# A change to a kernel

A Trainium2 kernel in raw Bass. Each change is traced through the code before it is run; then its result is given, and at the end why.

## The inputs

From the reference program:

~~~python
D_MODEL = 1024
BATCH = 1
SEQ = 256
DEPTH = 1
ATT_HEADS = 8
ATT_HEAD_DIM = 64
ATT_WIDTH = ATT_HEADS * ATT_HEAD_DIM
MOBA_BLOCK = 256
MOBA_TOPK = 3
MOBA_QBLOCK = 16
ROPE_THETA = 10000.0
HGRN_HEADS = 4
HGRN_KEY_DIM = 128
HGRN_VAL_DIM = 128
HGRN_FDIM = HGRN_HEADS * HGRN_KEY_DIM
HGRN_VDIM = HGRN_HEADS * HGRN_VAL_DIM
HGRN_CHUNK = 64
N_EXPERTS = 32
TOP_K = 4
D_EXPERT = 1024
SWIGLU_LIMIT = 7.0
SWIGLU_ALPHA = 1.702
MOE_BLOCK = 128
RMS_EPS = 1e-6
NEG = -1e30
IN_WIDTHS = [ATT_WIDTH, ATT_WIDTH, ATT_WIDTH,
             HGRN_FDIM, HGRN_FDIM, HGRN_VDIM, HGRN_VDIM,
             D_MODEL, D_MODEL]
D_IN = sum(IN_WIDTHS)
IN_SPLITS = list(np.cumsum(IN_WIDTHS)[:-1].tolist())
kernel_name = 'hybrid_moba_hgrn2_moe_block'
_drawn_inputs = setup_inputs
def setup_inputs(seed: int = 0) -> dict:
    key = jax.random.key(seed)
    ks = jax.random.split(key, 16)
    f32 = jnp.float32
    nrm = lambda k, shape, s: jax.random.normal(k, shape, f32) * s
    return {
        'x': jax.random.normal(ks[0], (BATCH, SEQ, D_MODEL), f32),
        'norm1_w': 1.0 + nrm(ks[1], (DEPTH, D_MODEL), 0.02),
        'w_in': nrm(ks[2], (DEPTH, D_MODEL, D_IN), D_MODEL ** -0.5),
        'moba_up': nrm(ks[3], (DEPTH, ATT_WIDTH, D_MODEL), ATT_WIDTH ** -0.5),
        'hgrn_lb_logits': nrm(ks[4], (DEPTH + 1, HGRN_FDIM), 0.1),
        'hgrn_norm_w': 1.0 + nrm(ks[5], (DEPTH, HGRN_VDIM), 0.02),
        'hgrn_up': nrm(ks[6], (DEPTH, HGRN_VDIM, D_MODEL), HGRN_VDIM ** -0.5),
        'w_out': nrm(ks[7], (DEPTH, D_MODEL, D_MODEL), D_MODEL ** -0.5),
        'norm2_w': 1.0 + nrm(ks[8], (DEPTH, D_MODEL), 0.02),
        'router_w': nrm(ks[9], (DEPTH, D_MODEL, N_EXPERTS), D_MODEL ** -0.5),
        'router_b': nrm(ks[10], (DEPTH, N_EXPERTS), 0.01),
        'w_gate_up': nrm(ks[11], (DEPTH, N_EXPERTS, D_MODEL, 2 * D_EXPERT), D_MODEL ** -0.5),
        'b_gate_up': nrm(ks[12], (DEPTH, N_EXPERTS, 2 * D_EXPERT), 0.01),
        'w_down': nrm(ks[13], (DEPTH, N_EXPERTS, D_EXPERT, D_MODEL), D_EXPERT ** -0.5),
        'b_down': nrm(ks[14], (DEPTH, N_EXPERTS, D_MODEL), 0.01),
        'final_norm_w': 1.0 + nrm(ks[15], (D_MODEL,), 0.02),
    }
def setup_inputs(seed=0):
    import zlib
    import numpy as np
    out = dict(_drawn_inputs(seed))
    spreads = {}
    factors = {'hgrn_lb_logits': 3.13,
     'hgrn_norm_w': 2.697,
     'b_gate_up': 8.0,
     'b_down': 8.0,
     'final_norm_w': 2.867}
    for name, (base, spread) in spreads.items():
        noise = np.random.default_rng([zlib.crc32(name.encode()), seed]).standard_normal(out[name].shape)
        drawn = base * np.exp(spread * noise) if base else spread * noise
        out[name] = __import__('jax').numpy.asarray(drawn.astype(out[name].dtype))
    for name, factor in factors.items():
        out[name] = (out[name] * factor).astype(out[name].dtype)
    return out
~~~

## The kernel

This version passes the check below. Parts that the changes do not touch are left out, as marked.

~~~python
import concourse.bass as bass
from concourse import mybir
from contextlib import ExitStack
F32 = mybir.dt.float32
F32R = mybir.dt.float32r
I32 = mybir.dt.int32
ALU = mybir.AluOpType
ACT = mybir.ActivationFunctionType
AX = mybir.AxisListType
P = 128
T = 256
TT = T // P
D = 1024
KD = D // P
HEADS, DH = 8, 64
GH, GK = 4, 128
CHUNK = 64
E = 32
TOPK = 4
CAP = 64
ROUNDS = T // CAP
DE = 1024
LIMIT, ALPHA = 7.0, 1.702
EPS = 1e-6
NEG = -1e30
BANKS = 8
SLOTS = 8
SCALE = DH ** -0.5
GROUP = 512
RING = 3
QA, KA, VA, QB, FB, IB, GB, GA0, GA1, GB0, GB1 = range(11)
LEVELS = [6, 5, 4, 3, 2, 1, 0]
NMASK = 7
DIAG = 6
LOADS = [FB, QB, QA, KA, VA, IB, GB, GA0, GA1, GB0, GB1, "mu", "hu", "wo0", "wo1"]
GATES = [("g0", GB, 0), ("g1", GB, 1)] + [(f"ga{j}", GA0 + j // 2, j % 2) for j in range(4)] + \
    [(f"gb{j}", GB0 + j // 2, j % 2) for j in range(4)]
PIECES = [(FB, 1, "dve", ("C", 0), None), (QB, 0, "dve", ("C", 1), None), (QB, 1, "dve", ("C", 0), "f1")] + \
    [(QA, j, "dve", ("A", j), None) for j in range(2)] + [(KA, j, "pool", ("B", j), None) for j in range(2)] + \
    [(VA, j, "dve", ("A", j), "qa1") for j in range(2)] + [(IB, j, "pool", ("B", j), "ka1") for j in range(2)] + \
    [(what, j, "dve", ("A", j), "va1" if n < 2 else GATES[n - 2][0]) for n, (_, what, j) in enumerate(GATES)] + \
    [("mu", j, "pool", ("Q", j), f"gb{2 + j // 2}") for j in range(4)] + \
    [("hu", j, "dve", ("Q", j), f"mu{j}") for j in range(4)] + \
    [("wo1", j, "dve", ("A", j), f"hu{2 * j + 1}") for j in range(2)]
AT_PIECE = {(p[0], p[1]): n for n, p in enumerate(PIECES)}
def lo_done(what, j):
    n = AT_PIECE[what, j]
    who = PIECES[n][2]
    return who, sum(1 for p in PIECES[:n + 1] if p[2] == who)
def bank_units():
    u = [("rows", "dve")] + [(f"xT{tt}{j}", "dve") for tt in range(TT) for j in range(2)]
    u += [("f0", "act"), ("f1", "act"), ("q0", "dve"), ("q1", "dve")]
    u += [("qa0", "act"), ("qa1", "act"), ("ka0", "act"), ("ka1", "act")]
    u += [("D", "dve"), ("X", "dve"), ("L6", "dve"), ("va0", "act"), ("L5", "dve"), ("L4", "dve"), ("va1", "act")]
    u += [("L3", "dve"), ("L2", "dve"), ("ib0", "act"), ("L1", "dve"), ("L0", "dve"), ("ib1", "act")]
    u += [("qT0", "act"), ("qT1", "act"), ("kT0", "act"), ("kT1", "act")]
    fill = ["g0", "g1", "ga0", "ga1", "ga2", "ga3", "gb0", "gb1", "gb2", "gb3"]
    for h in range(HEADS):
        u += [(f"sc{h}", "dve"), (fill[h], "act")] if h else [(fill[0], "act"), ("sc0", "dve")]
        if h >= 1:
            u += [(f"pT{h - 1}", "act")]
    u += [("o0", "act"), ("o1", "act"), (fill[8], "act"), ("pT7", "act"), ("ms0", "act"), ("ms1", "act")]
    u += [("ya0", "act"), ("ya1", "act"), (fill[9], "act")]
    u += [(f"mu{j}", "dve") for j in range(4)] + [(f"hu{j}", "dve") for j in range(4)]
    u += [(n, "dve") for n in ("wo00", "wo10", "wo01", "wo11", "h2T00", "h2T01", "rt0", "h2T10", "h2T11", "rt1", "rt", "pos", "all",
                              "wT")]
    return u
UNITS = bank_units()
AT_UNIT = {name: n for n, (name, _) in enumerate(UNITS)}
def drained(name):
    n = AT_UNIT[name]
    who = UNITS[n][1]
    return who, sum(1 for _, w in UNITS[:n + 1] if w == who)
class Steps:
    def __init__(self, eng, own):
        self.eng, self.own, self.count, self.last = eng, own, {}, None
    def did(self, ins, sem=None, by=1):
        sem = self.own if sem is None else sem
        key = sem.name
        self.count[key] = self.count.get(key, 0) + by
        ins.then_inc(sem, by)
        self.last = (sem, self.count[key])
    def settle(self):
        self.eng.wait_ge(*self.last)
def hybrid_block(nc, A, out):
    ctx = ExitStack()
    with ctx:
        def sb(name, shape, dt=F32):
            return ctx.enter_context(nc.sbuf_tensor(name, shape, dt))
        def sem(name):
            return ctx.enter_context(nc.semaphore(name))
        with ExitStack() as early:
            def over(name, pages, dt=F32R):
                return early.enter_context(nc.sbuf_tensor(name, [P, 1024 * pages], dt))[:]
# ... lines 95 to 108 left out
        with ExitStack() as later:
            later.enter_context(nc.sbuf_tensor("skip_m0", [P, 1024 * 9 + 768], F32))
            pick = later.enter_context(nc.sbuf_tensor("pick", [P, 256], F32R))[:].rearrange("p (f g s) -> p f g s", f=2, g=2)
            later.enter_context(nc.sbuf_tensor("skip_m8", [P, 1024], F32))
            bias_parts = later.enter_context(nc.sbuf_tensor("bias_parts", [P, 1024], F32R))[:]
        XN = sb("XN", [P, TT, D])
        M = sb("M", [P, 12 * 1024])
        S = sb("S", [P, SLOTS, 4096])
        X = sb("X", [P, TT, D])
        CST = sb("CST", [P, 1152])
        MSK = sb("MSK", [P, NMASK, CHUNK], I32)
        ROWS = sb("ROWS", [32, P])
        COLS = sb("COLS", [P, 32])
        SMALL = sb("SMALL", [P, 640])
# ... lines 123 to 129 left out
        SF = S[:].rearrange("p s n -> p (s n)")
        wr8 = [S[:, SLOTS - RING + s, :].rearrange("p (k n) -> p k n", k=KD) for s in range(RING)]
        wr4 = [S[:, SLOTS - RING + s, :].rearrange("p (k n) -> p k n", k=4) for s in range(RING)]
        def page(n, c=1):
            return SF[:, 1024 * n:1024 * (n + c)]
        qraw, kraw, rt1, rt2 = page(0), page(1), page(2), page(3)
        qs, kf, bcum, sgq = page(4), page(5), page(6), page(7)
        PT = page(4, 3).rearrange("p (h c) -> p h c", h=HEADS)
        DD = [page(8), page(9)]
        KQ = [page(10), page(11)]
        KX = page(12)
        logf = page(13)
        AT = page(14).rearrange("p (b h t) -> p b h t", b=2, h=GH)
        CT = page(15)[:, 0:512].rearrange("p (h t) -> p h t", h=GH)
        gT, oT, sq, rms = page(9), page(12), page(13), page(8)
        def mpage(n, c=1):
            return M[:, 1024 * n:1024 * (n + c)]
        QKT = mpage(0, 2).rearrange("p (a j t) -> p a j t", a=2, j=4)
        qT, kT = QKT[:, 0], QKT[:, 1]
        VI = mpage(2, 2).rearrange("p (a t n) -> p a t n", a=2, t=TT)
        va, ib = VI[:, 0], VI[:, 1]
        mixT = mpage(2, 2).rearrange("p (k t) -> p k t", k=KD)
        HT = mpage(4, 2).rearrange("p (k t) -> p k t", k=KD)
        HT1 = mpage(8, 2).rearrange("p (k t) -> p k t", k=KD)
        SM = mpage(6)[:, 0:768].rearrange("p (b c) -> p b c", b=2)
        reset = mpage(7)
        gaT, gbT = mpage(8, 2), mpage(10, 2)
        RW = mpage(6)[:, 0:KD * E].rearrange("p (k e) -> p k e", k=KD)
        RB = mpage(6)[:, 256:256 + E]
        lgT = mpage(6)[0:E, 512:512 + T]
        bias_raw = mpage(8)
        DN_B = mpage(8)[0:E, :]
        FW = mpage(11)
        hTe = mpage(0).rearrange("p (k s) -> p k s", k=KD)
        Y = mpage(1)
        gate, up = mpage(2)[:, 0:512], mpage(2)[:, 512:1024]
        sg, act = mpage(3)[:, 0:512], mpage(3)[:, 512:1024]
        actT = mpage(4)[:, 0:512].rearrange("p (c s) -> p c s", c=4)
        selT = mpage(4)[:, 512:768]
# ... lines 169 to 171 left out
        KEPT = sb("KEPT", [P, D])
        kept = [KEPT[:], mpage(10), mpage(5), mpage(6)]
        def h3(ap):
            return ap.rearrange("p (h t) -> p h t", h=GH)
# ... lines 176 to 186 left out
        CM = SMALL[:, 110:111]
# ... lines 188 to 196 left out
        CMI = sb("CMI", [1, 1], I32)
        def hi_part(where):
            buf, j = where
            if buf == "Q":
                return hi_a[:, 1024 * j:1024 * j + 1024].rearrange("p (k n) -> p k n", k=4)
            return {"A": hi_a, "B": hi_b, "C": hi_c}[buf][:, 2048 * j:2048 * j + 2048].rearrange("p (k n) -> p k n", k=KD)
        def raw_part(what, j, lo=False):
            s, kn = LOADS.index(what) % RING, 4 if what in ("mu", "hu") else KD
            whole = w_lo[s].rearrange("p (k n) -> p k n", k=kn) if lo else (wr4 if kn == 4 else wr8)[s]
            return whole[:, :, 256 * j:256 * j + 256]
        PS = [ctx.enter_context(nc.psum_tensor(f"PS{b}", [P, 512], F32)) for b in range(BANKS)]
# ... lines 208 to 210 left out
        def bank(name):
            return PS[AT_UNIT[name] % BANKS]
# ... lines 213 to 217 left out
        bank_filled = sem("bank_filled")
        drained_by = {"act": sem("drained_by_act"), "dve": sem("drained_by_dve")}
        act_step, dve_step, pool_step = sem("act_step"), sem("dve_step"), sem("pool_step")
        pool_ready = sem("pool_ready")
        eps_ready, root_ready, xn_ready = sem("eps_ready"), sem("root_ready"), sem("xn_ready")
        f_ready, logf_ready, sgq_ready = sem("f_ready"), sem("logf_ready"), sem("sgq_ready")
# ... lines 224 to 231 left out
        osq_ready, rms_ready, sig_ready, yb_ready, mix_ready = (
            sem(n) for n in ("osq_ready", "rms_ready", "sig_ready", "yb_ready", "mix_ready"))
        res_ready, root2_ready, xn2_ready = sem("res_ready"), sem("root2_ready"), sem("xn2_ready")
        lgmax_ready, lgexp_ready, mask_ready, wts_ready, rounds_ready = (
            sem(n) for n in ("lgmax_ready", "lgexp_ready", "mask_ready", "wts_ready", "rounds_ready"))
        ss3_ready, root3_ready, out_ready, out_stored = (
            sem(n) for n in ("ss3_ready", "root3_ready", "out_ready", "out_stored"))
        ident_loaded = sem("ident_loaded")
        hi_ready, lo_ready = sem("hi_ready"), {"dve": sem("lo_ready_dve"), "pool": sem("lo_ready_pool")}
        hT_hi_ready, hT_lo_ready = sem("hT_hi_ready"), sem("hT_lo_ready")
        mix_hi_ready, mix_lo_ready = sem("mix_hi_ready"), sem("mix_lo_ready")
        ya_lo_ready, o_ready, o_hi_ready = sem("ya_lo_ready"), sem("o_ready"), sem("o_hi_ready")
        first_loaded, cst_loaded, router_loaded = sem("first_loaded"), sem("cst_loaded"), sem("router_loaded")
        slot_loaded = [sem(f"slot_loaded{s}") for s in range(SLOTS)]
        kept_loaded, last_loaded = sem("kept_loaded"), sem("last_loaded")
        weights_used = sem("weights_used")
        selw_ready = sem("selw_ready")
        sel_ready, selT_filled, selT_drained = sem("sel_ready"), sem("selT_filled"), sem("selT_drained")
        gath_filled, hTe_ready = sem("gath_filled"), sem("hTe_ready")
        gu_filled, gu_drained = sem("gu_filled"), sem("gu_drained")
        gate_ready, sigm_ready, act_ready = sem("gate_ready"), sem("sigm_ready"), sem("act_ready")
        up_ready = sem("up_ready")
        actT_filled, actT_ready = sem("actT_filled"), sem("actT_ready")
        y_filled, y_ready, moe_done = sem("y_filled"), sem("y_ready"), sem("moe_done")
        def filled(eng, name):
            eng.wait_ge(bank_filled, AT_UNIT[name] + 1)
        def wait_drained(eng, name):
            who, n = drained(name)
            eng.wait_ge(drained_by[who], n)
# ... lines 261 to 265 left out
        for g in range(11):
            load_src[g] = wi[:, :, g * GROUP:(g + 1) * GROUP]
        last_unit = {FB: "f1", QB: "q1", QA: "qa1", KA: "ka1", VA: "va1", IB: "ib1", GB: "g1", GA0: "ga1",
                     GA1: "ga3", GB0: "gb1", GB1: "gb3", "mu": "mu3", "hu": "hu3", "wo0": "wo10", "wo1": "wo11"}
        wgu = A["w_gate_up"].rearrange("l e (s p k) n -> (l e) s p (k n)", p=P, k=2)
# ... lines 271 to 273 left out
        def form_lo(eng, tensor_tensor, what, j):
            n = AT_PIECE[what, j]
            eng.wait_ge(hi_ready, n + 1)
            tensor_tensor(raw_part(what, j, lo=True), raw_part(what, j), hi_part(PIECES[n][3]),
                          ALU.subtract).then_inc(lo_ready[PIECES[n][2]], 1)
        block = ctx.enter_context(nc.Block())
        @block.sync
        def _(sp):
# ... lines 282 to 284 left out
            def load(e, m, slot=None):
                e, s, slot = e + m // 6, m % 6, (m - 1) % SLOTS if slot is None else slot
                src = wgu[e, s] if s < 4 else wdn[e, s - 4]
                if len(src.shape) == 3:
                    src = src[0]
                sp.dma_start(S[:, slot, :], src).then_inc(slot_loaded[slot], 16)
            def keep(k):
                sp.dma_start(kept[k], wgu[1, 2, :, 1024 * k:1024 * k + 1024]).then_inc(kept_loaded, 16)
            for n, what in enumerate(LOADS):
# ... lines 294 to 309 left out
                if n == 1:
                    sp.dma_start(CST[:, 128:], A["cst"][:, 128:]).then_inc(cst_loaded, 16)
                    sp.dma_start(MSK[:], A["lmask"].rearrange("p (m t) -> p m t", t=CHUNK)).then_inc(lmask_loaded, 16)
            filled(sp, "hu3")
            for m in (2, 3, 5):
# ... lines 315 to 323 left out
            def used(q, m):
                i, s = q * 4 + m // 6, m % 6
                if s == 5:
                    sp.wait_ge(y_filled, i + 1)
                elif s == 3:
                    sp.wait_ge(gu_filled, i * 2 + 2)
                else:
                    sp.wait_ge(weights_used, i * 4 + min(s, 3) + 1)
            def load_four(q, e, stop=24):
                for m in range(stop):
                    used(q, m - SLOTS)
                    load(e, m)
# ... lines 336 to 354 left out
        def _(pool):
            st = Steps(pool, pool_step)
            st.did(nc.gpsimd.memset(reset, 1.0))
            st.settle()
            nc.gpsimd.memset(reset.rearrange("p (c t) -> p c t", t=CHUNK)[:, :, 0:1], 0.0).then_inc(pool_ready, 1)
            nc.gpsimd.memset(page(14), 0.0).then_inc(pool_ready, 1)
            pool.wait_ge(cst_loaded, 16)
            for raw, units, done in ((qraw, "qa", q_roped), (kraw, "ka", k_roped)):
# ... lines 363 to 383 left out
        def _(se):
# ... lines 385 to 387 left out
            with nc.allow_non_contiguous_dma(reason="8-byte pieces, once"):
                se.dma_start(n2w.rearrange("p (s k) -> p s k", k=2),
                             A["norm2_w"].rearrange("l (s p k) -> p (l s) k", p=P, k=2)).then_inc(n2w_loaded, 16)
            def root(dst, src, scale):
                return nc.scalar.activation(dst, src, ACT.Sqrt, bias=eps, scale=scale)
            se.wait_ge(eps_ready, 1)
# ... lines 394 to 400 left out
            st.did(nc.scalar.activation(lbd, lbd, ACT.Exp), lb_ready)
            def copy_out(name, dst, src=None):
                filled(se, name)
                st.did(nc.scalar.copy(dst, bank(name)[:] if src is None else src), drained_by["act"])
            def round_hi(what, j):
                n = AT_PIECE[what, j]
                if PIECES[n][4]:
                    filled(se, PIECES[n][4])
                m = LOADS.index(what)
                se.wait_ge(w_loaded[m % RING], 16 * (m // RING + 1))
                st.did(nc.scalar.copy(hi_part(PIECES[n][3]), raw_part(what, j)), hi_ready)
# ... lines 412 to 430 left out
            def decays(n):
                lv = LEVELS[n]
                h = 1 << lv
                d4 = DD[n % 2].rearrange("p (b f t) -> p b f t", f=2, t=h)
                se.wait_ge(diff_ready, n + 1)
                nc.scalar.activation(d4[:, :, 0, :], d4[:, :, 0, :], ACT.Exp, scale=-1.0)
                st.did(nc.scalar.activation(d4[:, :, 1, :], d4[:, :, 1, :], ACT.Exp), decay_ready)
            se.wait_ge(dec_in_ready, 1)
            bl = h3(bcum)[:, :, CHUNK - 1:T:CHUNK]
            st.did(nc.scalar.activation(dec.rearrange("p (c h) -> p h c", c=2), bl[:, :, 1:3], ACT.Exp), dec_ready)
            decays(0)
            se.wait_ge(dx_ready, 1)
            dx = h3(KX)[:, :, CHUNK:3 * CHUNK]
            st.did(nc.scalar.activation(dx, dx, ACT.Exp), dx_exp)
            decays(1)
            copy_out("qa0", qraw[:, 0:512])
            copy_out("qa1", qraw[:, 512:1024])
            for j in range(2):
                round_hi(VA, j)
            copy_out("ka0", kraw[:, 0:512])
            copy_out("ka1", kraw[:, 512:1024])
            decays(2)
            for j in range(2):
                round_hi(IB, j)
            copy_out("va0", va[:, 0, :])
            decays(3)
            decays(4)
            copy_out("va1", va[:, 1, :])
            decays(5)
            decays(6)
            for j in range(2):
                round_hi(GB, j)
            copy_out("ib0", ib[:, 0, :])
            copy_out("ib1", ib[:, 1, :])
            for name, dst in (("qT0", qT), ("qT1", qT), ("kT0", kT), ("kT1", kT)):
                j = int(name[2])
                copy_out(name, dst[:, 2 * j:2 * j + 2, :].rearrange("p a t -> p (a t)"))
            gates = [("g0", gT, 0), ("g1", gT, 1)] + [(f"ga{j}", gaT, j) for j in range(4)] + \
                [(f"gb{j}", gbT, j) for j in range(4)]
            def gate_out(n):
                name, dst, j = gates[n]
                copy_out(name, dst[:, 512 * j:512 * j + 512])
            def exps(h):
                se.wait_ge(smax_ready, h + 1)
                s = SM[:, h % 2, :]
                nc.scalar.activation(s[:, 0:128], s[:, 0:128], ACT.Exp, bias=nmx[:, 2 * h:2 * h + 1], scale=SCALE,
                                     accum_out=rsum[:, 2 * h:2 * h + 1])
                st.did(nc.scalar.activation(s[:, 128:384], s[:, 128:384], ACT.Exp, bias=nmx[:, 2 * h + 1:2 * h + 2],
                                            scale=SCALE, accum_out=rsum[:, 2 * h + 1:2 * h + 2]), exp_ready)
# ... lines 480 to 494 left out
            for dst, src in ((RW.rearrange("p (s k) e -> p s (k e)", k=2),
                              A["router_w"].rearrange("l (s p k) e -> p (l s) (k e)", p=P, k=2)),
                             (RB, A["router_b"].to_broadcast([P, E]))):
                se.dma_start(dst, src).then_inc(router_loaded, 16)
            for j in range(2):
                filled(se, f"ms{j}")
# ... lines 501 to 529 left out
            for x in range(4):
                se.dma_start(bias_raw[E * x:E * x + E, :], b_gu[x % 2]).then_inc(bias_loaded, 16)
            se.dma_start(FW, A["final_norm_w"].unsqueeze(0).to_broadcast([P, D])).then_inc(moe_small_loaded, 16)
            for n in range(2):
                for tt in range(TT):
# ... lines 535 to 554 left out
            def expert(i, b):
                for half in range(2):
                    se.wait_ge(gate_ready, 2 * i + half + 1)
                    c = slice(256 * half, 256 * half + 256)
                    nc.scalar.activation(sg[:, c], gate[:, c], ACT.Sigmoid, scale=ALPHA).then_inc(sigm_ready, 1)
            def drain_y(i, b):
                se.wait_ge(y_filled, i + 1)
                rows = slice(64 * b, 64 * b + 64)
                nc.scalar.copy(Y[rows, 0:512], multi[0:64, :])
                nc.scalar.copy(Y[rows, 512:1024], multi[64:128, :]).then_inc(y_ready, 1)
            def pair(p):
                expert(p * 2, 0)
                drain_y(p * 2, 0)
                expert(p * 2 + 1, 1)
                se.wait_ge(selT_filled, p + 1)
                nc.scalar.copy(selT, multi[:, 0:T]).then_inc(selT_drained, 1)
                drain_y(p * 2 + 1, 1)
# ... lines 572 to 603 left out
        def _(ve):
            st = Steps(ve, dve_step)
            v = nc.vector
            def drain(name, ins):
                st.did(ins, drained_by["dve"])
            st.did(v.memset(eps, EPS), eps_ready)
# ... lines 610 to 620 left out
            def weighted_T(name, tt, j, w, dst):
                filled(ve, name)
                drain(name, v.tensor_tensor(dst[:, 4 * j:4 * j + 4, P * tt:P * tt + P],
                                            bank(name)[:].rearrange("p (k t) -> p k t", k=4),
                                            w[:, 4 * j:4 * j + 4].unsqueeze(2).to_broadcast([P, 4, P]), ALU.mult))
# ... lines 626 to 633 left out
            def lo(what, j):
                form_lo(ve, v.tensor_tensor, what, j)
# ... lines 636 to 655 left out
            for j in range(2):
                ve.wait_ge(sgq_ready, j + 1)
                c = slice(512 * j, 512 * j + 512)
                drain(f"q{j}", v.tensor_tensor(qs[:, c], bank(f"q{j}")[:], sgq[:, c], ALU.mult))
            ve.wait_ge(drained_by["dve"], st.count[drained_by["dve"].name])
            st.did(v.tensor_scalar(SMALL[:, 608:609], eps, 1.0, None, ALU.mult), qk_ready)
            ve.wait_ge(logf_ready, 1)
            ve.wait_ge(pool_ready, 1)
            st.did(v.tensor_tensor_scan(bcum[:], reset, logf[:], 0.0, ALU.mult, ALU.add), dec_in_ready)
            st.settle()
            def differences(n):
                lv = LEVELS[n]
                h = 1 << lv
                if n >= 2:
                    ve.wait_ge(kq_ready, n - 1)
                if lv == 6:
                    d4 = DD[n % 2].rearrange("p (b f t) -> p b f t", f=2, t=h)
                    b4 = bcum.rearrange("p (b f t) -> p b f t", f=2, t=h)
                    v.tensor_tensor(d4[:, :, 0, :], b4[:, :, 0, :], b4[:, :, 0, h - 1:h].to_broadcast([P, 8, h]),
                                    ALU.subtract)
                    st.did(v.tensor_copy(d4[:, :, 1, :], b4[:, :, 1, :]), diff_ready)
                else:
                    n_b = 1024 // (2 * h)
                    d3 = DD[n % 2].rearrange("p (b t) -> p b t", t=2 * h)
                    b3 = bcum.rearrange("p (b t) -> p b t", t=2 * h)
                    st.did(v.tensor_tensor(d3, b3, b3[:, :, h - 1:h].to_broadcast([P, n_b, 2 * h]), ALU.subtract),
                           diff_ready)
            def factors(n):
                lv = LEVELS[n]
                h = 1 << lv
                ve.wait_ge(decay_ready, n + 1)
                if n >= 2:
                    filled(ve, f"L{LEVELS[n - 2]}")
                kq4, d4, k4, q4 = (a.rearrange("p (b f t) -> p b f t", f=2, t=h)
                                   for a in (KQ[n % 2], DD[n % 2], kf, qs))
                v.tensor_tensor(kq4[:, :, 0, :], k4[:, :, 0, :], d4[:, :, 0, :], ALU.mult)
                st.did(v.tensor_tensor(kq4[:, :, 1, :], q4[:, :, 1, :], d4[:, :, 1, :], ALU.mult), kq_ready)
            def cross_factors():
                kx, kq, b3, k3, q3 = (h3(a) for a in (KX, KQ[0], bcum, kf, qs))
                dx = h3(KX)
                C = CHUNK
                st.settle()
                v.tensor_tensor(dx[:, :, C:2 * C], b3[:, :, 2 * C - 1:2 * C].to_broadcast([P, GH, C]), b3[:, :, C:2 * C],
                                ALU.subtract)
                st.did(v.tensor_copy(dx[:, :, 2 * C:3 * C], b3[:, :, 2 * C:3 * C]), dx_ready)
                ve.wait_ge(dx_exp, 1)
                v.tensor_tensor(kx[:, :, C:2 * C], k3[:, :, C:2 * C], dx[:, :, C:2 * C], ALU.mult)
                v.tensor_tensor(kx[:, :, 2 * C:3 * C], q3[:, :, 2 * C:3 * C], dx[:, :, 2 * C:3 * C], ALU.mult)
                ve.wait_ge(dec_ready, 1)
                v.tensor_tensor(kx[:, :, 0:C], kq[:, :, 0:C], dec[:, 0:4].unsqueeze(2).to_broadcast([P, GH, C]), ALU.mult)
                st.did(v.tensor_tensor(kx[:, :, 3 * C:4 * C], kq[:, :, 3 * C:4 * C],
                                       dec[:, 4:8].unsqueeze(2).to_broadcast([P, GH, C]), ALU.mult), kx_ready)
            halves = AT.rearrange("p b h t -> p (b h) t")
            def take_level(name, m):
                filled(ve, name)
                for o in (0, CHUNK):
                    r = slice(o, o + CHUNK)
                    ins = v.copy_predicated(halves[r, :, r], MSK[r, m, :].unsqueeze(1).to_broadcast([CHUNK, 8, CHUNK]),
                                            bank(name)[r, :].rearrange("p (b t) -> p b t", t=CHUNK))
                drain(name, ins)
                st.settle()
            def take_level6():
                filled(ve, "L6")
                for b in range(2):
                    src = bank("L6")[CHUNK * b:CHUNK * b + CHUNK, 0:GH * CHUNK].rearrange("p (h t) -> p h t", h=GH)
                    ins = v.tensor_copy(AT[0:CHUNK, b, :, CHUNK:P], src)
                drain("L6", ins)
                st.settle()
            differences(0)
            differences(1)
            factors(0)
            cross_factors()
            ve.wait_ge(lmask_loaded, 16)
            ve.wait_ge(pool_ready, 2)
            factors(1)
            for j in range(2):
                lo(VA, j)
            take_level("D", DIAG)
            filled(ve, "X")
            drain("X", v.tensor_copy(CT.rearrange("p h t -> p (h t)"), bank("X")[:]))
            for n in range(len(LEVELS)):
                if n + 2 < len(LEVELS):
                    differences(n + 2)
                if LEVELS[n] == 6:
                    take_level6()
                else:
                    take_level(f"L{LEVELS[n]}", LEVELS[n])
                if n + 2 < len(LEVELS):
                    factors(n + 2)
            def softmax_max(h):
                filled(ve, f"sc{h}")
                if h >= 2:
                    filled(ve, f"pT{h - 2}")
                s = SM[:, h % 2, :]
                drain(f"sc{h}", v.tensor_tensor(s, bank(f"sc{h}")[:, 0:384], amask, ALU.add))
                st.settle()
                st.did(v.reduce_max(mx[:, 0:1], s[:, 0:128], AX.X))
                st.did(v.reduce_max(mx[:, 1:2], s[:, 128:384], AX.X))
                st.settle()
                st.did(v.tensor_scalar(nmx[:, 2 * h:2 * h + 2], mx, -SCALE, None, ALU.mult), smax_ready)
            def softmax_norm(h):
                ve.wait_ge(exp_ready, h + 1)
                s = SM[:, h % 2, :]
                st.did(v.reciprocal(rinv[:, 2 * h:2 * h + 2], rsum[:, 2 * h:2 * h + 2]))
                st.settle()
                v.tensor_scalar(s[:, 0:128], s[:, 0:128], rinv[:, 2 * h:2 * h + 1], None, ALU.mult)
                st.did(v.tensor_scalar(s[:, 128:384], s[:, 128:384], rinv[:, 2 * h + 1:2 * h + 2], None, ALU.mult),
                       prob_ready)
# ... lines 764 to 809 left out
            def residual(tt, n):
                name = f"wo{tt}{n}"
                filled(ve, name)
                xs = X[:, tt, 512 * n:512 * n + 512]
                drain(name, v.tensor_tensor(xs, bank(name)[:], xs, ALU.add))
                st.settle()
                st.did(v.tensor_copy(SMALL[:, 610:611], eps), res_ready)
            def normalise(tt):
                ve.wait_ge(root2_ready, tt + 1)
                st.did(v.reciprocal(rstd[:, tt:tt + 1], rroot[:, tt:tt + 1]))
                st.settle()
                for n in range(2):
                    c = slice(512 * n, 512 * n + 512)
                    st.did(v.tensor_scalar(XN[:, tt, c].rearrange("p (s k q) -> p s k q", s=2, k=2),
                                           X[:, tt, c].rearrange("p (s q k) -> p s k q", s=2, k=2),
                                           rstd[:, tt:tt + 1], None, ALU.mult), xn2_ready)
            def drain_logits(tt):
                filled(ve, f"rt{tt}")
                drain(f"rt{tt}", v.tensor_copy(lgT[:, P * tt:P * tt + P], bank(f"rt{tt}")[0:E, 0:P]))
# ... lines 829 to 886 left out
            def select(e):
                slots = iota[:, 0:CAP].unsqueeze(1).unsqueeze(1).to_broadcast([P, TT, 2, CAP])
                taken = posm[:, :, bass.ds(e, 2)].unsqueeze(3).to_broadcast([P, TT, 2, CAP])
                v.tensor_tensor(sel.rearrange("p t (f s) -> p t f s", f=2), slots, taken,
                                ALU.is_equal).then_inc(sel_ready, 1)
            def select_weighted(e):
                for tt in range(TT):
                    for f in range(2):
                        ins = v.tensor_scalar(selw[:, tt, CAP * f:CAP * f + CAP], iota[:, 0:CAP],
                                              posm[:, tt, bass.ds(e + f, 1)], wts[:, tt, bass.ds(e + f, 1)],
                                              ALU.is_equal, ALU.mult)
                ins.then_inc(selw_ready, 1)
            def bias_selector(e):
                rows = rowtab[:, :, bass.ds(e, 2)].unsqueeze(3).to_broadcast([P, 2, 2, CAP])
                v.tensor_copy(pick.rearrange("p f g s -> p g f s"), rows)
            def drain_gathered(p):
                for part, src in enumerate((gath, multi if isinstance(p, int) and p == 0 else gu[0])):
                    ve.wait_ge(gath_filled, p * 2 + part + 1)
                    v.tensor_tensor(hTe[:, 4 * part:4 * part + 4, :], src[:].rearrange("p (k s) -> p k s", k=4),
                                    n2w[:, 4 * part:4 * part + 4].unsqueeze(2).to_broadcast([P, 4, P]),
                                    ALU.mult).then_inc(hTe_ready, 1)
# ... lines 908 to 921 left out
            def drain_actT(i):
                ve.wait_ge(actT_filled, i + 1)
                v.tensor_copy(actT, multi[:].rearrange("p (c s) -> p c s", c=4)).then_inc(actT_ready, 1)
            def pair(p, e, last=False):
                activate(p * 2, 0)
                select_weighted(e)
# ... lines 928 to 980 left out
        def _(pe):
            mm, tr = nc.tensor.matmul, nc.tensor.transpose
            n_unit = [0]
            def begin(name):
                assert UNITS[n_unit[0]][0] == name, (name, UNITS[n_unit[0]])
                if n_unit[0] >= BANKS:
                    wait_drained(pe, UNITS[n_unit[0] - BANKS][0])
                return bank(name)
            def end(ins):
                ins.then_inc(bank_filled, 1)
                n_unit[0] += 1
            def weights(what, name):
                n = LOADS.index(what)
                if name == "f0":
                    pe.wait_ge(first_loaded, 16)
                else:
                    pe.wait_ge(w_loaded[n % RING], 16 * (n // RING + 1))
                return wr4[n % RING] if what in ("mu", "hu") else wr8[n % RING]
            def proj_T(name, what, j, src, kn=KD):
                ps, w = begin(name), weights(what, name)
                for a in range(2):
                    for k in range(kn):
                        c = P * (2 * j + a)
                        ins = mm(ps[:, T * a:T * a + T], w[:, k, c:c + P], src[:, k, :], start=(k == 0), stop=(k == kn - 1))
                end(ins)
            def proj(name, what, tt, src):
                ps, w = begin(name), weights(what, name)
                for k in range(KD):
                    if name == "wo00" and k % 2 == 0:
                        pe.wait_ge(mix_step, k // 2 + 1)
                    ins = mm(ps[:], src[:, k, P * tt:P * tt + P], w[:, k, :], start=(k == 0), stop=(k == KD - 1))
                end(ins)
            def transposed(name, tt, j):
                ps = begin(name)
                for a in range(4):
                    k = 4 * j + a
                    ins = tr(ps[:, P * a:P * a + P], XN[:, tt, P * k:P * k + P], ident)
                end(ins)
# ... lines 1019 to 1027 left out
            def wait_lo(what, j):
                who, n = lo_done(what, j)
                pe.wait_ge(lo_ready[who], n)
            def split_T(name, what, j, hi=hT_hi, lo=hT_lo, lo_there=(hT_lo_ready, 1), kn=KD):
                ps = begin(name)
                n = AT_PIECE[what, j]
                w_h, w_l = hi_part(PIECES[n][3]), raw_part(what, j, lo=True)
                pe.wait_ge(hi_ready, n + 1)
                for a in range(2):
                    for w, x in ((w_h, hi), (w_l, hi), (w_h, lo)):
                        if a == 0 and w is w_l:
                            wait_lo(what, j)
                        if a == 0 and x is lo:
                            pe.wait_ge(*lo_there)
                        for k in range(kn):
                            ins = mm(ps[:, T * a:T * a + T], w[:, k, P * a:P * a + P], x[:, k, :],
                                     start=(k == 0 and w is w_h and x is hi), stop=(k == kn - 1 and x is lo))
                end(ins)
# ... lines 1046 to 1069 left out
            def level(name):
                if name == "D":
                    pe.wait_ge(qk_ready, 1)
                    lhs, rhs = h3(kf), h3(qs)
                elif name == "X":
                    pe.wait_ge(kx_ready, 1)
                    lhs = rhs = h3(KX)
                else:
                    n = LEVELS.index(int(name[1]))
                    pe.wait_ge(kq_ready, n + 1)
                    lhs = rhs = h3(KQ[n % 2])
                ps = begin(name)
                C = CHUNK
                for h in range(GH):
                    if name == "X":
                        ins = mm(ps[:, P * h:P * h + P], lhs[:, h, 0:P], rhs[:, h, P:T], start=True, stop=True)
                    elif name == "L6":
                        for b in range(2):
                            ins = mm(ps[C * b:C * b + C, C * h:C * h + C], lhs[:, h, P * b:P * b + C],
                                     rhs[:, h, P * b + C:P * b + P], start=True, stop=True)
                    else:
                        for b in range(2):
                            for o in (0, C):
                                c = slice(P * b + o, P * b + o + C)
                                ins = mm(ps[o:o + C, C * (GH * b + h):C * (GH * b + h) + C], lhs[:, h, c], rhs[:, h, c],
                                         start=True, stop=True)
                end(ins)
            for name in ("D", "X", "L6"):
                level(name)
            split("va0", VA, 0)
            level("L5")
            level("L4")
            split("va1", VA, 1)
            level("L3")
            level("L2")
# ... lines 1105 to 1117 left out
            def probs_T(h):
                ps = begin(f"pT{h}")
                pe.wait_ge(prob_ready, h + 1)
                for a in range(3):
                    ins = tr(ps[:, P * a:P * a + P], SM[:, h % 2, P * a:P * a + P], ident)
                end(ins)
            split_T(*GATES[0])
            wait_drained(pe, "kT1")
            for h in range(HEADS):
                ps = begin(f"sc{h}")
                r = slice(64 * (h % 2), 64 * (h % 2) + 64)
                for c, q, k in ((0, 0, 0), (128, 1, 1), (256, 1, 0)):
                    ins = mm(ps[:, c:c + P], qT[r, h // 2, P * q:P * q + P], kT[r, h // 2, P * k:P * k + P],
                             start=True, stop=True)
                end(ins)
                if h >= 1:
                    split_T(*GATES[h])
                if h >= 1:
                    probs_T(h - 1)
            wait_drained(pe, "ib1")
            wait_drained(pe, "L0")
            wait_drained(pe, "X")
            for j in range(2):
                ps = begin(f"o{j}")
                for a in range(2):
                    h = 2 * j + a
                    c = slice(P * h, P * h + P)
                    mm(ps[:, T * a:T * a + P], ib[:, 0, c], AT[:, 0, h, :], start=True, stop=True)
                    mm(ps[:, T * a + P:T * a + T], ib[:, 1, c], AT[:, 1, h, :], start=True, stop=False)
                    ins = mm(ps[:, T * a + P:T * a + T], ib[:, 0, c], CT[:, h, :], start=False, stop=True)
                end(ins)
            split_T(*GATES[8])
            probs_T(7)
            for j in range(2):
                ps = begin(f"ms{j}")
                pe.wait_ge(osq_ready, j + 1)
                end(mm(ps[:], ones, sq[:, 512 * j:512 * j + 512], start=True, stop=True))
            wait_drained(pe, "pT7")
            for j in range(2):
                ps = begin(f"ya{j}")
                for a in range(2):
                    for q, k, c in ((0, 0, 0), (1, 1, 128), (1, 0, 256)):
                        for f in range(2):
                            h = 4 * j + 2 * a + f
                            ins = mm(ps[64 * f:64 * f + 64, T * a + P * q:T * a + P * q + P],
                                     va[:, k, 64 * h:64 * h + 64], PT[:, h, c:c + P], start=(c < 256), stop=(c != 128))
                end(ins)
# ... lines 1165 to 1179 left out
            def keep_clock(n, free_bank):
                for _ in range(n):
                    mm(free_bank[:], ident, CST[:, 0:512], start=True, stop=True)
            def logits_T(tt):
                ps = begin(f"rt{tt}")
                pe.wait_ge(router_loaded, 32)
                for k in range(KD):
                    if k % 4 == 0:
                        wait_drained(pe, f"h2T{tt}{k // 4}")
                    ins = mm(ps[0:E, 0:P], RW[:, k, :], HT[:, k, P * tt:P * tt + P], start=(k == 0), stop=(k == KD - 1))
                end(ins)
# ... lines 1191 to 1216 left out
            def gather(p):
                pe.wait_ge(sel_ready, p + 1)
                for part, dst in enumerate((gath, multi if isinstance(p, int) and p == 0 else gu[0])):
                    for a in range(4):
                        k = 4 * part + a
                        for tt in range(TT):
                            ins = mm(dst[:, P * a:P * a + P], XN[:, tt, P * k:P * k + P], sel[:, tt, :],
                                     start=(tt == 0), stop=(tt == TT - 1))
                    ins.then_inc(gath_filled, 1)
            def combine():
                for tt in range(TT):
                    for n in range(2):
                        mm(acc[tt][n][:], selT[:, P * tt:P * tt + P], Y[:, 512 * n:512 * n + 512],
                           start=False, stop=True, skip_group_check=True)
            def arrived(q, m, opening):
                if opening and m == SLOTS:
                    pe.wait_ge(kept_loaded, 64)
                    return None
                slot, before = (m, 0) if opening and m < SLOTS else ((m - 1) % SLOTS, q * 3 + (m - 1) // SLOTS)
                pe.wait_ge(slot_loaded[slot], before * 16 + 16)
                return slot
            def gate_up(q, i, m, b, opening, final=False):
                tok = slice(CAP * b, CAP * b + CAP)
                def one(half, k, slot, kk):
                    for g in range(2):
                        c = 1024 * g + 512 * half
                        w = kept[2 * kk + g][:, c - 1024 * g:c - 1024 * g + 512] if slot is None else \
                            gu_slot[slot][:, kk, c:c + 512]
                        ins = mm(gu[half][64 * g:64 * g + 64, :], hTe[:, k, tok], w, start=(k == 0), stop=(k == KD - 1))
                    return ins
                for s in range(4):
# ... lines 1248 to 1264 left out
                    else:
                        for half in range(2):
                            for kk in range(2):
                                ins = one(half, 6 + kk, slot, kk)
                            ins.then_inc(gu_filled, 1)
            def down(q, i, m, opening, final=False):
                pe.wait_ge(act_ready, i * 2 + 2)
                pe.wait_ge(y_ready, i + 1)
# ... lines 1273 to 1276 left out
                for kh in range(2):
                    slot = arrived(q, m + kh, opening)
                    for k in range(4):
                        if final and kh == 1 and k == 2:
                            pe.wait_ge(last_loaded, 16)
                        for n in range(2):
                            ins = mm(multi[64 * n:64 * n + 64, :], actT[:, k, 64 * kh:64 * kh + 64],
                                     dn_slot[slot][:, k, 512 * n:512 * n + 512], start=(kh == 0 and k == 0),
                                     stop=(kh == 1 and k == 3))
                    ins.then_inc(y_filled if kh else weights_used, 1)
            def four(q, first=None):
                for h in range(2):
                    p, i, m = q * 2 + h, q * 4 + 2 * h, 12 * h
                    opening = first == "biases"
                    pe.wait_ge(hTe_ready, 1 if opening and h == 0 else p * 2 + 2)
                    gate_up(q, i, m, 0, opening)
                    if h == 1 or first != "biases":
# ... lines 1294 to 1341 left out
_INS = ['x', 'norm1_w', 'w_in', 'moba_up', 'hgrn_lb_logits', 'hgrn_norm_w', 'hgrn_up', 'w_out', 'norm2_w', 'router_w',
# ... lines 1343 to 1367 left out
def kernel(**inputs):
# ... lines 1369 to 1375 left out
    for name, a in [(n, _np.ascontiguousarray(inputs[n])) for n in _INS] + [("cst", cst), ("lmask", lmask)]:
        arrays[f"in_{name}_dram"] = a
        args[name] = nc.dram_tensor(f"in_{name}_dram", a.shape, _mybir.dt.from_np(a.dtype), kind="ExternalInput").ap()
    out = nc.dram_tensor("out_0_dram", (1, T, D), F32, kind="ExternalOutput").ap()
# ... lines 1380 to 1383 left out
~~~

## The check

Each version is built for the chip and then run in the instruction-level simulator with its race detector on. The run must end, and the outputs must be finite and agree with the reference within bounds. A version can fail by a data race, a semaphore race, a deadlock, NaN or inf, wrong values, a read of memory that it has not written, or a refusal by the build. The simulator fills memory that was never written with NaN and refuses most reads of bytes that still belong to an earlier tile.

## Change 1, to the kernel above

~~~diff
--- before.py
+++ after.py
@@ -51,7 +51,7 @@
     u = [("rows", "dve")] + [(f"xT{tt}{j}", "dve") for tt in range(TT) for j in range(2)]
     u += [("f0", "act"), ("f1", "act"), ("q0", "dve"), ("q1", "dve")]
     u += [("qa0", "act"), ("qa1", "act"), ("ka0", "act"), ("ka1", "act")]
-    u += [("D", "dve"), ("X", "dve"), ("L6", "dve"), ("va0", "act"), ("L5", "dve"), ("L4", "dve"), ("va1", "act")]
+    u += [("D", "dve"), ("X", "act"), ("L6", "act"), ("va0", "act"), ("L5", "dve"), ("L4", "dve"), ("va1", "act")]
     u += [("L3", "dve"), ("L2", "dve"), ("ib0", "act"), ("L1", "dve"), ("L0", "dve"), ("ib1", "act")]
     u += [("qT0", "act"), ("qT1", "act"), ("kT0", "act"), ("kT1", "act")]
     fill = ["g0", "g1", "ga0", "ga1", "ga2", "ga3", "gb0", "gb1", "gb2", "gb3"]
@@ -139,7 +139,7 @@
         KQ = [page(10), page(11)]
         KX = page(12)
         logf = page(13)
-        AT = page(14).rearrange("p (b h t) -> p b h t", b=2, h=GH)
+        AT = page(14).rearrange("p (g f t) -> p g f t", g=2 * GH, f=2)
         CT = page(15)[:, 0:512].rearrange("p (h t) -> p h t", h=GH)
         gT, oT, sq, rms = page(9), page(12), page(13), page(8)
         def mpage(n, c=1):
@@ -241,6 +241,7 @@
         hT_hi_ready, hT_lo_ready = sem("hT_hi_ready"), sem("hT_lo_ready")
         mix_hi_ready, mix_lo_ready = sem("mix_hi_ready"), sem("mix_lo_ready")
         ya_lo_ready, o_ready, o_hi_ready = sem("ya_lo_ready"), sem("o_ready"), sem("o_hi_ready")
+        o_upper = sem("o_upper")
         first_loaded, cst_loaded, router_loaded = sem("first_loaded"), sem("cst_loaded"), sem("router_loaded")
         slot_loaded = [sem(f"slot_loaded{s}") for s in range(SLOTS)]
         kept_loaded, last_loaded = sem("kept_loaded"), sem("last_loaded")
@@ -449,6 +450,9 @@
                 round_hi(VA, j)
             copy_out("ka0", kraw[:, 0:512])
             copy_out("ka1", kraw[:, 512:1024])
+            se.wait_ge(pool_ready, 2)
+            copy_out("X", CT.rearrange("p h t -> p (h t)"))
+            copy_out("L6", AT[0:CHUNK, :, 1, :], bank("L6")[0:CHUNK, :].rearrange("p (g t) -> p g t", t=CHUNK))
             decays(2)
             for j in range(2):
                 round_hi(IB, j)
@@ -705,21 +709,10 @@
                 v.tensor_tensor(kx[:, :, 0:C], kq[:, :, 0:C], dec[:, 0:4].unsqueeze(2).to_broadcast([P, GH, C]), ALU.mult)
                 st.did(v.tensor_tensor(kx[:, :, 3 * C:4 * C], kq[:, :, 3 * C:4 * C],
                                        dec[:, 4:8].unsqueeze(2).to_broadcast([P, GH, C]), ALU.mult), kx_ready)
-            halves = AT.rearrange("p b h t -> p (b h) t")
             def take_level(name, m):
                 filled(ve, name)
-                for o in (0, CHUNK):
-                    r = slice(o, o + CHUNK)
-                    ins = v.copy_predicated(halves[r, :, r], MSK[r, m, :].unsqueeze(1).to_broadcast([CHUNK, 8, CHUNK]),
-                                            bank(name)[r, :].rearrange("p (b t) -> p b t", t=CHUNK))
-                drain(name, ins)
-                st.settle()
-            def take_level6():
-                filled(ve, "L6")
-                for b in range(2):
-                    src = bank("L6")[CHUNK * b:CHUNK * b + CHUNK, 0:GH * CHUNK].rearrange("p (h t) -> p h t", h=GH)
-                    ins = v.tensor_copy(AT[0:CHUNK, b, :, CHUNK:P], src)
-                drain("L6", ins)
+                drain(name, v.copy_predicated(AT[:, :, 0, :], MSK[:, m, :].unsqueeze(1).to_broadcast([P, 8, CHUNK]),
+                                              bank(name)[:].rearrange("p (g t) -> p g t", t=CHUNK)))
                 st.settle()
             differences(0)
             differences(1)
@@ -731,14 +724,10 @@
             for j in range(2):
                 lo(VA, j)
             take_level("D", DIAG)
-            filled(ve, "X")
-            drain("X", v.tensor_copy(CT.rearrange("p h t -> p (h t)"), bank("X")[:]))
             for n in range(len(LEVELS)):
                 if n + 2 < len(LEVELS):
                     differences(n + 2)
-                if LEVELS[n] == 6:
-                    take_level6()
-                else:
+                if LEVELS[n] != 6:
                     take_level(f"L{LEVELS[n]}", LEVELS[n])
                 if n + 2 < len(LEVELS):
                     factors(n + 2)
@@ -1085,7 +1074,8 @@
                         ins = mm(ps[:, P * h:P * h + P], lhs[:, h, 0:P], rhs[:, h, P:T], start=True, stop=True)
                     elif name == "L6":
                         for b in range(2):
-                            ins = mm(ps[C * b:C * b + C, C * h:C * h + C], lhs[:, h, P * b:P * b + C],
+                            c = C * (GH * b + h)
+                            ins = mm(ps[0:C, c:c + C], lhs[:, h, P * b:P * b + C],
                                      rhs[:, h, P * b + C:P * b + P], start=True, stop=True)
                     else:
                         for b in range(2):
@@ -1139,12 +1129,20 @@
             wait_drained(pe, "X")
             for j in range(2):
                 ps = begin(f"o{j}")
-                for a in range(2):
-                    h = 2 * j + a
-                    c = slice(P * h, P * h + P)
-                    mm(ps[:, T * a:T * a + P], ib[:, 0, c], AT[:, 0, h, :], start=True, stop=True)
-                    mm(ps[:, T * a + P:T * a + T], ib[:, 1, c], AT[:, 1, h, :], start=True, stop=False)
-                    ins = mm(ps[:, T * a + P:T * a + T], ib[:, 0, c], CT[:, h, :], start=False, stop=True)
+                heads = [(T * a, 2 * j + a, slice(P * (2 * j + a), P * (2 * j + a) + P)) for a in range(2)]
+                for o, h, c in heads:
+                    for b in range(2):
+                        mm(ps[:, o + P * b:o + P * b + P], ib[0:CHUNK, b, c],
+                           AT[0:CHUNK, GH * b + h].rearrange("p f t -> p (f t)"), start=(o == 0 and b == 0), stop=True,
+                           skip_group_check=True)
+                for o, h, c in heads:
+                    ins = mm(ps[:, o + P:o + T], ib[:, 0, c], CT[:, h, :], start=False, stop=True, skip_group_check=True)
+                ins.then_inc(o_upper, 1)
+                pe.wait_ge(o_upper, j + 1)
+                for o, h, c in heads:
+                    for b in range(2):
+                        ins = mm(ps[:, o + P * b + CHUNK:o + P * b + P], ib[CHUNK:P, b, c],
+                                 AT[CHUNK:P, GH * b + h, 0, :], start=False, stop=True, skip_group_check=True)
                 end(ins)
             split_T(*GATES[8])
             probs_T(7)
~~~

### Trace

1. The diff, hunk by hunk:
   - `bank_units`: `X` and `L6` move from "dve" to "act".
   - `AT` (page 14) is viewed as `[128, g=8, f=2, t=64]`.
   - New semaphore `o_upper`.
   - ScalarE gains a wait on `pool_ready` and copies of `X` (to `CT`) and `L6` (to `AT`).
   - VectorE: `take_level` becomes one 128-partition `copy_predicated`; `take_level6` and the `X` copy go.
   - PE `level("L6")` writes partitions 0:64 and 512 columns.
   - PE `o0`/`o1`: new matmul order, flags, row halves and the `o_upper` wait.

2. Unit numbers: rows 0, xT 1-4, f0 5, f1 6, q0 7, q1 8, qa0 9, qa1 10, ka0 11, ka1 12, D 13, X 14, L6 15, va0 16, L5 17, L4 18, va1 19, L3 20, L2 21, ib0 22, L1 23, L0 24, ib1 25. `drained` counts one owner's units in this order. Act units: f0, f1, qa0, qa1, ka0, ka1, X, L6, va0, va1, ib0, ib1. The ScalarE code issues ka1, X, L6, then va0, so X is count 7 and L6 count 8. VectorE goes q0, q1, D, L5, L4, L3, and `if LEVELS[n] != 6` skips only L6. Both counts match their copies.

3. Can the earlier ScalarE wait form a cycle? `copy_out("X")` needs bank_filled 15. PE needs `kx_ready`, from `cross_factors`, which waits `decay_ready` 1 (through `factors(0)`), `dx_exp` and `dec_ready`. ScalarE gives all three before qa0. L6 needs bank_filled 16 and `kq_ready` 1, also set by then. `begin("X")` needs f1 drained, and `begin("L6")` needs q0. VectorE's path to `kx_ready` waits on nothing after the new ScalarE copies. `pool_ready` 2 comes from two memsets at the top of the Pool stream. No cycle.

4. After those copies ScalarE reaches `decays(2)`, needing `diff_ready` 3. VectorE gets there through `factors(1)` (`decay_ready` 2, given before qa0), `lo(VA)` (`hi_ready`, rounded before ka0), D, then `differences(2)`. Next, `factors(2)` waits decay 3 and `filled L6`. PE fills D, X, L6 without decay 3. The last `factors` call, `factors(6)`, waits L2 filled, and the factors that PE needs for that are earlier ones. ScalarE's later `round_hi(IB)` feeds only ib units. Progress holds.

5. Bank reuse: X is in bank 6 and L6 in bank 7. `ib0` (22) uses bank 6 and `begin` waits X's act count 7; `L1` (23) uses bank 7 and waits L6's count 8. D is in bank 5, read by VectorE while ScalarE reads 6 or 7: different banks. No PSUM conflict.

6. `AT` bytes. The former element `(b,h,t)` is at 512b+128h+t; the new `(g,f,t)` is at 128g+64f+t, with g=4b+h. Storage is identical for a flattened `(f t)`. Diagonal-level rows 0:64 still land in t 0:64. Rows 64:128 used to land in t 64:128 and now land in f=0. Their readers are checked in step 10.

7. The merged operation takes out, mask and data all as `[128,8,64]`. The PSUM matmul for o=0 or 64 puts block g at columns 64g of rows o:o+64, so `bank(name)` as `(g t)` agrees. Mask row p is the same `MSK[p,m,:]` as before. Unselected locations hold the Pool zero, since VectorE waits `pool_ready` 2 before D. One PSUM data input and an SBUF mask are legal.

8. L6 matmuls: b=0,h=0 goes to column 0, b=0,h=3 to 192, b=1,h=0 to 256, b=1,h=3 to 448. Together they write rows 0:64 × columns 0:512. ScalarE reads exactly that, shaped `[64,8,64]`, into f=1 of rows 0:64. Nothing unwritten is read. Does this race VectorE's `copy_predicated`? That touches f=0 only, so the bytes are disjoint. The Pool memset covers both and ScalarE waits 2 before writing: ordered.

9. `CT` moves from VectorE to ScalarE. Its source is ordered by `filled(se, "X")`, and that fill follows `kx_ready`, hence earlier VectorE work. PE's `wait_drained(pe, "X")` now names act count 7. L6 has no explicit wait at the reader; is it covered? `wait_drained(pe, "ib1")` asks act count 12, beyond L6's 8, and the Trainium skill's TensorE page states that ScalarE is strict FIFO. `wait_drained(pe, "L0")` covers all f=0 writes. Closed.

   Waits lost with `take_level6`: its `filled(ve, "L6")` and its settle. `KQ[0]` read by `cross_factors` and rewritten by `factors(2)` still has D's settle between them, and PE's L6 read is guarded by `filled L6`. `DD[0]` is guarded by `kq_ready` 1.

10. Output arithmetic for j=0. Heads: (o=0,h=0), (o=256,h=1). Upper matmuls contract 64 keys, rows 0:64, against flat f,t = 128 queries: f=0 gives queries 0:64 and f=1 queries 64:128. Outputs are 0:128, 128:256, 256:384, 384:512. CT adds block 0's 128 keys to 128:256 and 384:512. Lower matmuls contract rows 64:128 with f=0 and add to 64:128, 192:256, 320:384, 448:512, exactly queries 64:128 of each block. Rows 64:128 with f=1 are never read. For j=1, h=2,3 repeat this with g=2,6,3,7. The sums equal the old ones.

11. Flags: `start` is true only at o=0,b=0. By the Trainium skill's PSUM page it clears bits for the whole bank across the written quadrants, here all four with M=128. The next three upper matmuls find clear bits and overwrite; CT and lower matmuls find set bits and add. No second start clears a partial sum. `skip_group_check=True` is on all of them, as `combine` already uses it.

12. Row tiles: upper K=64 uses array rows 0:64, lower rows 64:128, same bank. The PSUM page warns that different row tiles must not write one bank at once. Between them, `CT` matmuls span all 128 rows, and `ins.then_inc(o_upper, 1)` is on the last of them, with `wait_ge(o_upper, j + 1)`: values 1 and 2. The TensorE page says matmuls complete in program order, so that increment also covers the upper ones. Lower o0 and upper o1 are different row tiles but in successive units, hence different banks. The following `split_T` is in another bank too. `o_upper` has a single incrementing engine, the same one that waits, so no other increment can meet the wait.

13. Operand legality: partition starts 0 and 64 match in `ib` and `AT`. Moving widths are 128 or 64. `AT[0:CHUNK, g]` flattens contiguously. The `ib` halves were written by ScalarE and covered by the ib1 wait. Names `CHUNK`, `GH` and `C` are in scope, and `halves` has no remaining printed use. Left-out lines are not used for this point.

14. Weighing: no certain fault appears in counts, layout, bits or ordering. The riskiest new access is the lower-row accumulation into a bank just written by the upper row tile; `pe.wait_ge(o_upper, j + 1)` closes it. Second is ScalarE's interleaved write into `AT`, closed by disjoint f indices and `pool_ready` 2. The forecast is a pass.

Verdict before the run: it passes the check (chance of passing: 88 in 100).

### Result

The version passed the check. It also gave the right result on a Trainium2 chip.

## Why change 1 passed

A near version failed with a data race:

~~~text
PsumBankConflict: PSUM bank conflict (core 0): PE WRITE(PS5) and the earlier PE WRITE(PS5) both use PSUM bank 5, partitions 0-31, and nothing orders them: the earlier instruction is PE instruction #939 and engine PE is only synchronized with PE instructions through #833. PSUM collision: two Tensor Engine matmuls from different row tiles (stationary operands at SBUF partitions 0 and 64, tiling mode 64x128) write the same PSUM bank quadrant (partitions 0-127 and 0-127) without ordering. The PE array runs different row tiles of one tiling mode concurrently; on trn2 this is NRT error 1004 (PSUM_COLLISION) at 4 or more fp32 columns per matmul and silently wrong sums at 1-2 columns.
[cut]
~~~

From that version to this one:

~~~diff
--- before.py
+++ after.py
@@ -242,4 +242,5 @@
         mix_hi_ready, mix_lo_ready = sem("mix_hi_ready"), sem("mix_lo_ready")
         ya_lo_ready, o_ready, o_hi_ready = sem("ya_lo_ready"), sem("o_ready"), sem("o_hi_ready")
+        o_upper = sem("o_upper")
         first_loaded, cst_loaded, router_loaded = sem("first_loaded"), sem("cst_loaded"), sem("router_loaded")
         slot_loaded = [sem(f"slot_loaded{s}") for s in range(SLOTS)]
@@ -1129,14 +1130,18 @@
             for j in range(2):
                 ps = begin(f"o{j}")
-                for a in range(2):
-                    h = 2 * j + a
-                    c = slice(P * h, P * h + P)
+                heads = [(T * a, 2 * j + a, slice(P * (2 * j + a), P * (2 * j + a) + P)) for a in range(2)]
+                for o, h, c in heads:
                     for b in range(2):
-                        o = T * a + P * b
-                        mm(ps[:, o:o + P], ib[0:CHUNK, b, c], AT[0:CHUNK, GH * b + h].rearrange("p f t -> p (f t)"),
-                           start=True, stop=False)
-                        mm(ps[:, o + CHUNK:o + P], ib[CHUNK:P, b, c],
-                           AT[CHUNK:P, GH * b + h, 0, :], start=False, stop=(b == 0))
-                    ins = mm(ps[:, T * a + P:T * a + T], ib[:, 0, c], CT[:, h, :], start=False, stop=True)
+                        mm(ps[:, o + P * b:o + P * b + P], ib[0:CHUNK, b, c],
+                           AT[0:CHUNK, GH * b + h].rearrange("p f t -> p (f t)"), start=(o == 0 and b == 0), stop=True,
+                           skip_group_check=True)
+                for o, h, c in heads:
+                    ins = mm(ps[:, o + P:o + T], ib[:, 0, c], CT[:, h, :], start=False, stop=True, skip_group_check=True)
+                ins.then_inc(o_upper, 1)
+                pe.wait_ge(o_upper, j + 1)
+                for o, h, c in heads:
+                    for b in range(2):
+                        ins = mm(ps[:, o + P * b + CHUNK:o + P * b + P], ib[CHUNK:P, b, c],
+                                 AT[CHUNK:P, GH * b + h, 0, :], start=False, stop=True, skip_group_check=True)
                 end(ins)
             split_T(*GATES[8])
~~~

The change could most easily have broken in the `o0`/`o1` units. Each product with `AT` over 128 keys is split into matmuls whose stationary operands are `ib[0:CHUNK, b, c]` and `ib[CHUNK:P, b, c]`, starting at SBUF partitions 0 and 64. Both kinds write the same bank. The rule comes from the message and from the Trainium skill's PSUM page: different row tiles of one tiling mode may not write one bank quadrant unordered, because the array runs them concurrently.

The near version issued the upper and lower matmuls back to back, with no semaphore between them. Its message names PE instruction #939 as the earlier write to PS5, with PE synchronized with itself only through #833, and row tiles at partitions 0 and 64. The pair is therefore one upper and one lower matmul of an `o` unit; which head and block is not printed.

In this version all upper matmuls come first, then the full-height `CT` matmuls. `ins.then_inc(o_upper, 1)` sits on the last of them, and `pe.wait_ge(o_upper, j + 1)` holds the lower ones until it has completed. The regrouping also gives one `start` per bank, at `o == 0 and b == 0`. The later upper matmuls find clear bits and overwrite, and the `CT` and lower matmuls find set bits and add.

The trace in hindsight. The forecast was right. Step 12 decided it: it named the row tiles at partitions 0 and 64 in one bank and closed them with `ins.then_inc(o_upper, 1)` and the wait for values 1 and 2. The near version's run confirms that this hazard is real. Step 11's reading of the `start` flags agrees with the PSUM page and with the correct result on the chip. The pass settles the doubts about progress in steps 3 and 4, and the chip run supports the `AT` layout of steps 6 to 10. Step 2's absolute counts and step 3's wait for `f1` also rest on the drains of `f0` and `f1`, whose ScalarE code is not printed; the change does not touch them, and the pass agrees.

To carry over. When a contraction is split into matmuls of one tiling mode whose stationary operands start at different SBUF partitions and write one PSUM bank quadrant, check that a wait on the last matmul of one row tile or on a later matmul, or an explicit drain, comes before the first of the other, and that no matmul has `start` true while another partial sum in that bank quadrant is still to be added to.
